# A change to a kernel

A Trainium2 kernel in raw Bass for eight cores. Each change is traced through the code before it is run; then its result is given, and at the end why.

## The inputs

From the reference program:

~~~python
D_MODEL = 1024
BATCH = 8
SEQ = 2048
DEPTH = 4
DEC_BATCH = 128
DEC_SEQ = 4
PAST_LEN = 16384
PAGE_SIZE = 128
N_AB = (DEPTH + 1) // 2
N_C = DEPTH // 2
D_POOL = D_MODEL // 2
POOL_WINDOWS = (2, 4, 8, 16)
N_POOL_GROUPS = len(POOL_WINDOWS)
POOL_GROUP = D_POOL // N_POOL_GROUPS
POOL_HIST = max(POOL_WINDOWS) - 1
D_GMLP = D_MODEL // 2
GMLP_CHUNK = 128
H_GMLP = 4
GMLP_HEAD = D_GMLP // H_GMLP
D_IN_AB = D_POOL + 2 * D_GMLP
D_MIX_AB = D_POOL + D_GMLP
D_CONV = D_MODEL
CONV_WIDTH = 31
CONV_HIST = CONV_WIDTH - 1
D_FF = 4 * D_MODEL
EPS = 1e-6
kernel_name = 'pool_gmlp_conformer_hybrid_step'
def setup_inputs(seed: int = 0) -> dict:
    key = jax.random.key(seed)
    ks = jax.random.split(key, 24)
    f32 = jnp.float32
    def nrm(k, shape, s):
        return s * jax.random.normal(k, shape, f32)
    return {
        'x_prompt': nrm(ks[0], (BATCH, SEQ, D_MODEL), 1.0),
        'x_sample': nrm(ks[1], (DEC_BATCH, DEC_SEQ, D_MODEL), 1.0),
        'state_pool': nrm(ks[2], (N_AB, DEC_BATCH, POOL_HIST, D_POOL), 1.0),
        'state_conv': nrm(ks[3], (N_C, DEC_BATCH, CONV_HIST, D_CONV), 0.5),
        'norm_mix': 1.0 + nrm(ks[4], (DEPTH, D_MODEL), 0.02),
        'norm_ffn': 1.0 + nrm(ks[5], (DEPTH, D_MODEL), 0.02),
        'norm_final': 1.0 + nrm(ks[6], (D_MODEL,), 0.02),
        'ab_w_in': nrm(ks[7], (N_AB, D_MODEL, D_IN_AB), D_MODEL ** -0.5),
        'ab_pool_w': nrm(ks[8], (N_AB, N_POOL_GROUPS, POOL_GROUP, POOL_GROUP), POOL_GROUP ** -0.5),
        'ab_pool_scale': 1.0 + nrm(ks[9], (N_AB, D_POOL), 0.02),
        'ab_ln_g': 1.0 + nrm(ks[10], (N_AB, D_GMLP), 0.02),
        'ab_ln_b': nrm(ks[11], (N_AB, D_GMLP), 0.02),
        'ab_ws': nrm(ks[12], (N_AB, H_GMLP, GMLP_CHUNK, GMLP_CHUNK), GMLP_CHUNK ** -0.5),
        'ab_bs': 1.0 + nrm(ks[13], (N_AB, H_GMLP, GMLP_CHUNK), 0.02),
        'ab_w_out': nrm(ks[14], (N_AB, D_MIX_AB, D_MODEL), D_MIX_AB ** -0.5),
        'c_w_pw1': nrm(ks[15], (N_C, D_MODEL, 2 * D_CONV), D_MODEL ** -0.5),
        'c_w_dw': nrm(ks[16], (N_C, CONV_WIDTH, D_CONV), CONV_WIDTH ** -0.5),
        'c_b_dw': nrm(ks[17], (N_C, D_CONV), 0.02),
        'c_ln_g': 1.0 + nrm(ks[18], (N_C, D_CONV), 0.02),
        'c_ln_b': nrm(ks[19], (N_C, D_CONV), 0.02),
        'c_w_pw2': nrm(ks[20], (N_C, D_CONV, D_MODEL), D_CONV ** -0.5),
        'ffn_w1': nrm(ks[21], (DEPTH, D_MODEL, D_FF), D_MODEL ** -0.5),
        'ffn_w2': nrm(ks[22], (DEPTH, D_FF, D_MODEL), D_FF ** -0.5),
    }
~~~

## The kernel

This version passes the check below. Parts that the changes do not touch are left out, as marked.

~~~python
import numpy as np
import concourse.bass as bass
import concourse.mybir as mybir
from concourse.bass_utils import run_bass_kernel_spmd
F32 = mybir.dt.float32
BF16 = mybir.dt.bfloat16
U8 = mybir.dt.uint8
AF = mybir.ActivationFunctionType
ALU = mybir.AluOpType
NCORES = 8
D = 1024
SEQ = 2048
NS = 64
NSEQ = 16
NTOK = SEQ + NS
# ... lines 16 to 19 left out
NB = 64
# ... lines 21 to 41 left out
    def up(self, key, by=1):
        self.n += by
        self.points[key] = self.n
        return self.sem, by
    def at(self, key):
        return self.sem, self.points.get(key, 0) if self.points.get("counting") else self.points[key]
# ... lines 48 to 51 left out
    def wait_ge(self, sem, val):
        if val > self.seen.get(sem.name, 0):
            self.seen[sem.name] = val
            self.e.wait_ge(sem, val)
# ... lines 56 to 64 left out
        before = self.freed.get(b)
# ... lines 66 to 71 left out
TILES = [Tile(512 * t, 512) for t in range(4)] + [Tile(SEQ, NS)]
def write_program(tables):
# ... lines 74 to 78 left out
    xT = din("xT", [D, NTOK])
    spT = din("spT", [2, 512, NSEQ, 15])
    sp_tm = din("sp_tm", [2, NSEQ, 15, 512])
    scP = din("scP", [2, 128, NB, 4, NSEQ])
    wP_d = din("wP", [2, 128, NB, ND * 8])
# ... lines 84 to 98 left out
    w_pw2_d = din("c_w_pw2", [2, D, D])
    w1_d = din("ffn_w1", [DEPTH, D, 4 * D])
    w2_d = din("ffn_w2", [DEPTH, 4 * D, D])
    yT = dout("yT", [D, NTOK])
    npp = dout("npp", [2, 512, 15])
    nps_old = dout("nps_old", [2, NSEQ, 11, 512])
    nps_new = dout("nps_new", [2, 512, NS])
    ncp = dout("ncp", [2, 128, 8, 32])
    ncs_old = dout("ncs_old", [2, NSEQ, 26, D])
    ncs_new = dout("ncs_new", [2, 128, 8, NS])
    gv = dout("gv", [2, NS, 512])
    PE, ACT, DVE, POOL, SP = (Engine(e) for e in (nc.tensor, nc.scalar, nc.vector, nc.gpsimd, nc.sync))
    def signal(name):
        return Signal(nc, name, tables.setdefault(name, {"counting": True}))
    d_const, d_blk = signal("d_const"), signal("d_blk")
    d_x = [signal("d_x%d" % i) for i in range(6)]
# ... lines 115 to 121 stand in the diff
    d_y = signal("d_y")
    ssum = signal("ssum")
    hacc, oacc = signal("hacc"), signal("oacc")
    vacc, aacc, uacc, macc, gacc, pacc, rsum = (signal(n) for n in ("vacc", "aacc", "uacc", "macc", "gacc", "pacc", "rsum"))
    sacc, cacc, conv, lsum, csum = (signal(n) for n in ("sacc", "cacc", "conv", "lsum", "csum"))
    squared, logged, rooted = signal("squared"), signal("logged"), signal("rooted")
    relued, vgelu, acopied, ugelu, vlog, vroot, pmixed = (
        signal(n) for n in ("relued", "vgelu", "acopied", "ugelu", "vlog", "vroot", "pmixed"))
    sigm, stgs, convw, convsq, meansq, silued, clog, croot = (
        signal(n) for n in ("sigm", "stgs", "convw", "convsq", "meansq", "silued", "clog", "croot"))
    warmed = signal("warmed")
    ready, added, normed, hid, xnew = (signal(n) for n in ("ready", "added", "normed", "hid", "xnew"))
    vstat, vnorm, pooledr, gpart, gated = (signal(n) for n in ("vstat", "vnorm", "pooledr", "gpart", "gated"))
    glu, built, cvcopy, cstat, cnorm, csamp = (signal(n) for n in ("glu", "built", "cvcopy", "cstat", "cnorm", "csamp"))
    halo, summed, zeroed = signal("halo"), signal("summed"), signal("zeroed")
    def sb(name, shape, dt=F32):
        return nc.alloc_sbuf_tensor(name, list(shape), dt)
    X = sb("X", [128, 8, NTOK])
    A = sb("A", [128, 8 * NTOK], BF16)
    Av = A[:].rearrange("p (c t) -> p c t", t=NTOK)
# ... lines 142 to 144 left out
    mean_b = sb("mean_b", [128, 128], BF16)
    blk8 = sb("blk8_sb", [128, 16, 8], BF16)
    eps_t, warm = sb("eps_t", [128, 1]), sb("warm", [128, 1])
    n_rt, s_rt = sb("n_rt", [128, 512]), sb("s_rt", [128, NS])
    WORKB = 40960
    work = sb("work", [128, WORKB], U8)
    psum = nc.alloc_psum_tensor("psum", [128, 8, 512], F32)
    banks = Banks()
# ... lines 153 to 183 left out
    pw2 = wview(0, [8, D], BF16)
    gluP = A[:, 0:NB * GC].rearrange("p (b s) -> p b s", s=GC)
    gsP = wview(16384, [NB, ND, NSEQ], BF16)
    gl, hs_s = wview(26624, [8, NS], F32), wview(28672, [8, NS], BF16)
    stg_s = wview(29696, [8, 4, NSEQ], BF16)
    sgs = [wview(30720 + 2048 * j, [512], F32) for j in range(2)]
    csv = wview(26624, [NB, NSEQ], F32)
# ... lines 191 to 196 left out
    Ds, rs_s = wview(20480, [8, NS], F32), wview(24576, [NS], F32)
    cvb_s, sqb_s = wview(22528, [8, NS], BF16), wview(23552, [8, NS], BF16)
# ... lines 199 to 207 left out
    PSS = 3
    def ps_mean(t):
        return 4 + 2 * (t % 2)
    def ps_sq(t):
        return 5 + 2 * (t % 2)
# ... lines 213 to 215 left out
    def late_norm(l):
        return AB_NORMS[l][4][0] if l % 2 == 0 else ("f", l, 1)
# ... lines 218 to 240 left out
    def norm_dst(key):
# ... lines 242 to 244 left out
        return Av[:, :, t.x0:t.x0 + t.n]
# ... lines 246 to 249 left out
    def x_ready(key, half=1):
        kind, l, t = key
        if kind == "f":
            return xnew.at(("p", l, t, 7))
        if kind == "y":
            return xnew.at(last_x(DEPTH, t))
        if l == 0:
            return d_x[half if t == 0 else t + 1].at("x")
        return xnew.at(last_x(l, t))
    def oct_(ap):
        return ap.rearrange("p (s q) -> p q s", q=8)
    def by8(ap):
        return ap.rearrange("p (q s) -> p q s", q=8)
    def smp(ap):
# ... lines 264 to 269 stand in the diff
    def last_x(l, t):
        return ("o", l - 1, 3, t, 7)
    def sp_program():
        xv = xT.rearrange("(c p) t -> p c t", p=128)
        for h in range(2):
            SP.e.dma_start(out=X[:, 4 * h:4 * h + 4, 0:512], in_=xv[:, 4 * h:4 * h + 4, 0:512]).then_inc(*d_x[h].up("x", 16))
        SP.e.dma_start(out=pcols[:], in_=pcols_d).then_inc(*d_const.up("pcols", 16))
# ... lines 277 to 300 left out
        for l in (1, 3):
            SP.wait_ge(*d_gl.at((l, "p")))
        SP.wait_ge(*d_old.at(3))
    def sp_ab_params(l):
        i = l // 2
        if l > 0:
            SP.wait_ge(*csum.at(("p", l - 1, 4, 7)))
        for dst, src in ((Cst, bs_d[i].partition_broadcast(128)), (maskT, maskT_d), (bdmask, bdmask_d),
                         (invcnt, invcnt_d)):
            SP.e.dma_start(out=dst, in_=src).then_inc(*d_abp.up(l, 16))
    def sp_ab(l):
        i = l // 2
        SP.e.dma_start(out=nps_old[i], in_=sp_tm[i, :, 4:15, :]).then_inc(*d_old.up(l, 16))
        SP.wait_ge(*vnorm.at((l, 3, 3)))
        SP.e.dma_start(out=lng_bc, in_=lng_d[i].partition_broadcast(128)).then_inc(*d_lnbc.up(l, 16))
        SP.e.dma_start(out=lnb_bc, in_=lnb_d[i].partition_broadcast(128)).then_inc(*d_lnbc.up(l, 16))
        SP.wait_ge(*acopied.at((l, 3, 3)))
        with nc.allow_non_contiguous_dma(reason="small rows of state and history"):
# ... lines 319 to 327 left out
        SP.e.dma_start(out=nps_new[i].rearrange("(c p) t -> p c t", p=128), in_=a_cmp).then_inc(*d_st.up((l, "s"), 16))
        SP.wait_ge(*vnorm.at((l, 4, "gv")))
        SP.e.dma_start(out=gv[i], in_=vf[:NS, 0, :]).then_inc(*d_gv.up(l, 16))
    def sp_c(l):
        i = l // 2
        SP.e.dma_start(out=ncs_old[i], in_=sc_tm[i, :, 4:30, :]).then_inc(*d_old.up(l, 16))
        SP.wait_ge(*glu.at((l, 4, 7)))
        SP.e.dma_start(out=ncs_new[i], in_=gl).then_inc(*d_gl.up((l, "s"), 16))
        SP.wait_ge(*stgs.at(l))
        SP.wait_ge(*zeroed.at((l, "new")))
        with nc.allow_non_contiguous_dma(reason="16 new columns"):
            for q in range(4):
                for ii in range(8):
                    SP.e.dma_start(out=gsP[q:128:8, ii:NB:8, 4, :],
# ... lines 342 to 350 stand in the diff
                SP.wait_ge(*cacc.at((l, 3, 7)))
            if blk == 32:
                for cc in range(8):
                    SP.wait_ge(*d_sh[cc][0].at((l, NSH - 1)))
# ... lines 355 to 360 stand in the diff
                for ii in range(8):
                    SP.e.dma_start(out=Ds[16 * ii:16 * ii + 16, :, 16 * r:16 * r + 16], in_=csv[r:128:8, ii:NB:8, :]
                                   ).then_inc(*d_sos.up(l, 16))
    def load(page, j, key, dst, src):
        POOL.e.dma_start(out=dst, in_=src).then_inc(*d_w[page][j].up(key, 16))
    def load_w1(l, q):
        p, wv = w1_page(l, q), w1_d[l].rearrange("(kc p) n -> p kc n", p=128)
# ... lines 368 to 373 left out
    def load_va(l, j):
        wv = w_in_d[l // 2].rearrange("(kc p) n -> p kc n", p=128)
        lo = 1024 if j == 0 else 0
        load(VA, j, (l, "va"), rview(VA, 4096 * j, 8, 512), wv[:, :, lo:lo + 512])
    def load_u(l):
        wv = w_in_d[l // 2].rearrange("(kc p) n -> p kc n", p=128)
        load(U, 0, (l, "u"), rview(U, 0, 8, 512), wv[:, :, 512:1024])
        load(U, 1, (l, "u"), rview(U, 4096, 4, 128), pool_w_d[l // 2].rearrange("g c d -> c g d"))
    def load_out(l):
        load(OUT, 0, (l, "out"), rview(OUT, 0, 8, D), w_out_d[l // 2].rearrange("(kc p) n -> p kc n", p=128))
    def load_pw1(l, j):
        load(PW1[j], 0, (l, "pw1"), rview(PW1[j], 0, 8, D),
             w_pw1_d[l // 2].rearrange("(kc p) n -> p kc n", p=128)[:, :, j * D:(j + 1) * D])
    def pool_program():
# ... lines 388 to 394 left out
        POOL.e.dma_start(out=blk8[:], in_=blk8_d.rearrange("p (c r) -> p c r", r=8)).then_inc(*d_blk.up("blk", 16))
        for l in range(DEPTH):
# ... lines 397 to 405 left out
            else:
                POOL.wait_ge(*silued.at((l, 3, 3)))
                load_w1(l, 0)
                POOL.wait_ge(*silued.at((l, 3, 5)))
                load_w2(l, 0)
                POOL.wait_ge(*silued.at((l, 3, 7)))
# ... lines 412 to 436 left out
    def pool_ws(l):
        i = l // 2
        if l > 0:
            POOL.wait_ge(*csum.at(("p", l - 1, 4, 7)))
        POOL.e.dma_start(out=wmT, in_=wsT_d[i].rearrange("h s t -> s h t")).then_inc(*d_ws.up(l, 16))
        POOL.e.dma_start(out=wmTs, in_=wsTs_d[i].rearrange("h s t -> s h t")).then_inc(*d_ws.up(l, 16))
    def pool_ab(l):
        if l > 0:
            POOL.wait_ge(*csum.at(("p", l - 1, 4, 7)))
        POOL.e.memset(a_ext[:, :, 0:15], 0.0).then_inc(*halo.up((l, 0)))
        for T in range(5):
# ... lines 448 to 451 left out
            for g in range(4):
# ... lines 453 to 464 left out
                for step in range(g + 1):
# ... lines 466 to 472 left out
                    POOL.e.tensor_tensor(out=sl(dst, lo, L), in0=sl(cur, lo, L), in1=sl(cur, lo - sh, L - sh), op=ALU.add
# ... lines 474 to 478 left out
    def shuffle_in(eng, j, l, c, i0, i1):
        eng.wait_ge(*glu.at((l, 3, c)))
# ... lines 481 to 484 left out
        POOL.e.dma_start(out=wPs[c % 2], in_=wP_d[l // 2, :, 8 * c:8 * c + 8, :]).then_inc(*d_wP[c % 2].up((l, c), 16))
    def pool_c(l):
# ... lines 487 to 489 left out
        POOL.wait_ge(*d_gv.at(l - 1))
        POOL.e.memset(gsP[:, :, 4, :], 0.0).then_inc(*zeroed.up((l, "new")))
        POOL.e.memset(gluP[:, :, 0:HALO], 0.0).then_inc(*zeroed.up((l, "halo")))
# ... lines 493 to 508 stand in the diff
        pe_norm(("a", 0, 0))
        for l in range(DEPTH):
            (pe_ab if l % 2 == 0 else pe_c)(l)
            pe_ffn(l)
    def pe_take(key, sig, point, b=None):
        b, before = banks.take(key, (sig, point), b)
        if before:
            PE.wait_ge(*before[0].at(before[1]))
        return b
    def pe_norm(key):
        n = TILES[key[2]].n
        b = pe_take(("n",) + key, logged, key)
        PE.wait_ge(*added.at(key))
        PE.e.matmul(psum[:, b, :n], lhsT=ones_b[:], rhs=norm_dst(key)[:, 0, :], start=True, stop=True).then_inc(*ssum.up(key))
    def mm8(out, lhs, rhs):
        for k in range(8):
            ins = PE.e.matmul(out, lhsT=lhs(k), rhs=rhs(k), start=(k == 0), stop=(k == 7), skip_group_check=True)
        return ins
    def pe_project(acc, key, w, ti):
        t = TILES[ti]
        for o in range(8):
            if ti < 4 or o == 0:
                b = pe_take(key + (o if ti < 4 else 7,), xnew, key + (o if ti < 4 else 7,))
            cols = psum[:, b, :] if ti < 4 else smp(psum[:, b, :])[:, o, :]
            ins = mm8(cols, lambda k: w[:, k, o * 128:(o + 1) * 128], lambda k: Av[:, k, t.x0:t.x0 + t.n])
            if ti < 4 or o == 7:
                ins.then_inc(*acc.up(key + (o,)))
    def pe_ffn(l):
        def hidden(q, ti):
            t, p, key = TILES[ti], w1_page(l, q), ffn_norm(l, q, ti)
            w1 = rview(p, 0, 8, 1024)
# ... lines 540 to 545 stand in the diff
                if ti < 4 or j == 0:
                    b = pe_take(("h", l, q, ti, j if ti < 4 else 7), hid, (l, q, ti, j if ti < 4 else 7))
                if j % 4 == 0:
                    PE.wait_ge(*d_w[p][j // 4].at((l, "w1", q)))
                    PE.wait_ge(*normed.at(("f", l, ti, 7)))
                cols = psum[:, b, :] if ti < 4 else smp(psum[:, b, :])[:, j, :]
                ins = mm8(cols, lambda k: w1[:, k, j * 128:(j + 1) * 128], lambda k: Av[:, k, t.x0:t.x0 + t.n])
                if ti < 4 or j == 7:
                    ins.then_inc(*hacc.up((l, q, ti, j)))
        def outer(q, ti, key=None):
# ... lines 556 to 560 left out
            for o in range(8):
                if key and o == 5:
                    pe_norm(key)
                point = ("o", l, q, ti, o if ti < 4 else 7)
                if ti < 4 or o == 0:
                    b = pe_take(point, xnew, point)
                cols = psum[:, b, :] if ti < 4 else smp(psum[:, b, :])[:, o, :]
                ins = mm8(cols, lambda k: w2[:, k, o * 128:(o + 1) * 128], lambda k: hb[:, k, :t.n])
                if ti < 4 or o == 7:
                    ins.then_inc(*oacc.up(point))
# ... lines 571 to 580 left out
        if l == DEPTH - 1:
            pe_norm(("y", l, 3))
            pe_norm(("y", l, 4))
    def pe_ab_gate(l, T):
        PE.wait_ge(*vnorm.at((l, T, 3 if T < 4 else "z")))
        for hd in range(4):
            if T < 4:
                b = pe_take(("g", l, T, hd), gpart, (l, T, hd))
                for k2 in range(4):
                    ins = PE.e.matmul(psum[:, b, 128 * k2:128 * k2 + 128], lhsT=zb[:, k2, hd * 128:(hd + 1) * 128],
                                      rhs=wmT[:, hd, :], start=(k2 == 0), stop=(k2 == 3), skip_group_check=True)
                ins.then_inc(*gacc.up((l, T, hd)))
# ... lines 593 to 595 left out
            ins = PE.e.matmul(smp(psum[:, b, :])[:, hd, :], lhsT=zb[:NS, 0, hd * 128:(hd + 1) * 128], rhs=wmTs[:, hd, :],
                              start=(hd == 0), stop=(hd == 3), skip_group_check=True)
            if hd == 3:
                ins.then_inc(*gacc.up((l, 4, 3)))
    def pe_ab_mix(l, T):
        t, pw = TILES[T], rview(U, 4096, 4, 128)
        PE.wait_ge(*d_w[U][1].at((l, "u")))
        for g in range(4):
# ... lines 604 to 606 left out
            ins = PE.e.matmul(psum[:, b, :] if T < 4 else smp(psum[:, b, :])[:, g, :], lhsT=pw[:, g, :],
                              rhs=Av[:, g, t.x0:t.x0 + t.n], start=True, stop=True, skip_group_check=True)
            ins.then_inc(*macc.up((l, T, g)))
    def pe_ab(l):
        w_v, w_a, w_u = rview(VA, 0, 8, 512), rview(VA, 4096, 8, 512), rview(U, 0, 8, 512)
        def four(acc, name, freed, T, w, mix=False):
            t = TILES[T]
            for c in range(4):
                if mix and c == 2 and T < 4:
                    pe_ab_mix(l, T - 1)
                if T < 4:
                    b = pe_take((name, l, T, c), freed, (l, T, c))
                elif c == 0:
                    b = pe_take((name, l, 4, 3), freed, (l, "cmp") if freed is acopied else (l, 4, 3))
                cols = psum[:, b, :] if T < 4 else smp(psum[:, b, :])[:, c, :]
                ins = mm8(cols, lambda k: w[:, k, c * 128:(c + 1) * 128], lambda k: Av[:, k, t.x0:t.x0 + t.n])
                if T < 4 or c == 3:
                    ins.then_inc(*acc.up((l, T, c)))
            if mix and T == 4:
                pe_ab_mix(l, 3)
        def proj(ti, key=None):
# ... lines 628 to 633 left out
        for T in range(5):
# ... lines 635 to 651 left out
            if T == 0:
                PE.wait_ge(*ready.at(("ws", l)))
                b = pe_take(("rs", l), ready, ("cst", l))
# ... lines 655 to 659 left out
    def pe_c(l):
        w_c, w_s = rview(PW1[0], 0, 8, D), rview(PW1[1], 0, 8, D)
        for ti in MIXT:
            t, h = TILES[ti], norm_dst(("c", l, ti))
            for c in range(8):
                if ti in C_NORM and c == 5:
                    pe_norm(("c", l, C_NORM[ti]))
                if ti < 4:
                    b1 = pe_take(("c", l, ti, c), glu, (l, ti, c) if ti < 3 else (l, "new", c))
                    b2 = pe_take(("s", l, ti, c), sigm, (l, ti, c))
                elif c == 0:
                    b1 = pe_take(("c", l, 4, 7), glu, (l, 4, 7))
                    b2 = pe_take(("s", l, 4, 7), sigm, (l, 4, 7))
# ... lines 673 to 677 left out
                ins = mm8(o2, lambda k: w_s[:, k, c * 128:(c + 1) * 128], lambda k: h[:, k, :])
                if ti < 4 or c == 7:
                    ins.then_inc(*sacc.up((l, ti, c)))
                ins = mm8(o1, lambda k: w_c[:, k, c * 128:(c + 1) * 128], lambda k: h[:, k, :])
                if ti < 4 or c == 7:
                    ins.then_inc(*cacc.up((l, ti, c)))
        def sums(c, pair):
            for t in pair:
                if c == 0:
                    pe_take(("lm", l, t), cnorm, (l, t, 3, "mean"), ps_mean(t))
                    pe_take(("lq", l, t), cstat, (l, t), ps_sq(t))
                PE.wait_ge(*cvcopy.at((l, t, c)))
                PE.e.matmul(psum[:, ps_mean(t), :], lhsT=mean_b[:], rhs=cvb[t % 2], start=(c == 0), stop=(c == 7),
                            skip_group_check=True)
                PE.wait_ge(*convsq.at((l, t, c)))
                PE.e.matmul(psum[:, ps_sq(t), :], lhsT=mean_b[:], rhs=sqb[t % 2], start=(c == 0), stop=(c == 7),
                            skip_group_check=True).then_inc(*lsum.up((l, t, c)))
        PE.wait_ge(*zeroed.at((l, "halo")))
        PE.wait_ge(*d_hc.at(l))
        PE.wait_ge(*d_shs.at(l))
        for blk in range(NB):
            c = blk // 8
            if blk % 8 == 0:
                PE.wait_ge(*d_sh[c][0].at((l, NSH - 1)))
# ... lines 702 to 719 stand in the diff
        def group(t, o, b=None):
            b = pe_take(("p", l, t, o), xnew, ("p", l, t, o), b)
# ... lines 722 to 738 stand in the diff
                PE.wait_ge(*convsq.at((l, "s")))
                for x, src in ((0, cvb_s), (1, sqb_s)):
                    for c in range(8):
# ... lines 742 to 755 stand in the diff
        act_squares(("a", 0, 0), 1)
        act_root(("a", 0, 0))
        for l in range(DEPTH):
            (act_ab if l % 2 == 0 else act_c)(l)
            act_ffn(l)
    def act_squares(key, half):
        t = TILES[key[2]]
        lo, hi = (4 * half, 4 * half + 4) if t.n == 512 else (0, 8)
        if half and t.n < 512:
            return
        ACT.wait_ge(*x_ready(key, half))
# ... lines 767 to 770 left out
    def act_log(key):
# ... lines 772 to 775 left out
        ACT.e.activation(out=norm_rt(key)[:, :n], in_=psum[:, banks.of[("n",) + key], :n], func=AF.Ln, scale=1.0 / D,
# ... lines 777 to 783 left out
    def act_ffn(l):
        evictions = [(q, ti, j) for q in range(4) for ti in range(5) for j in (range(8) if ti < 4 else [7])]
        for n, (q, ti, j) in enumerate(evictions):
# ... lines 787 to 789 left out
                ACT.wait_ge(*gated.at((l, 3, 3)))
            if n >= 2:
                ACT.wait_ge(*hid.at((l,) + evictions[n - 2]))
            ACT.e.activation(out=rbs[n % 2], in_=psum[:, banks.of["h", l, q, ti, j], :], func=AF.Relu
# ... lines 794 to 800 stand in the diff
                    act_squares(key, 0)
                if j == 1 or ti == 4:
                    act_squares(key, 1)
                if j == 7:
# ... lines 805 to 811 left out
    def act_ab_mix(l, T):
        t = TILES[T]
        for g in range(4):
            ACT.wait_ge(*macc.at((l, T, g)))
            ps = psum[:, banks.of["m", l, T, g], :] if T < 4 else smp(psum[:, banks.of["m", l, 4, 3], :])[:, g, :]
            ACT.e.activation(out=Av[:, g, t.x0:t.x0 + t.n], in_=ps, func=AF.Identity, scale=pc(PC_PSCALE + l // 2 * 4 + g)
                             ).then_inc(*pmixed.up((l, T, g)))
    def act_ab(l):
        ACT.wait_ge(*d_const.at("pcols"))
        def gelu_u(T):
            for c in range(4) if T < 4 else [3]:
# ... lines 823 to 827 left out
                if T < 4:
                    out, ps = u[:, c, :], psum[:, banks.of["u", l, T, c], :]
                else:
                    out, ps = u_s, smp(psum[:, banks.of["u", l, 4, 3], :])[:, 0:4, :]
                ACT.e.activation(out=out, in_=ps, func=AF.Gelu).then_inc(*ugelu.up((l, T, c)))
        for T in range(5):
# ... lines 834 to 839 left out
            for k2 in range(ns):
# ... lines 841 to 843 left out
                ACT.e.activation(out=vf[:m, k2, :], in_=psum[:m, banks.of["v", l, T, k2], :], func=AF.Gelu
# ... lines 845 to 879 left out
    def act_c(l):
        i = l // 2
        n = 0
        for ti in MIXT:
            for c in range(8) if ti < 4 else [7]:
                if ti in C_NORM:
                    key = "c", l, C_NORM[ti]
                    if c == 0:
                        if ti in (1, 2):
                            ACT.wait_ge(*cacc.at((l, ti - 1, 7)))
# ... lines 890 to 892 left out
                if n >= 2:
                    ACT.wait_ge(*glu.at(gates[n - 2]))
                ps, sg = psum[:, banks.of["s", l, ti, c], :], sgs[n % 2]
                ACT.e.activation(out=by8(sg) if ti < 4 else sg, in_=oct_(ps) if ti < 4 else ps, func=AF.Sigmoid
                                 ).then_inc(*sigm.up((l, ti, c)))
                gates = (gates if n else []) + [(l, ti, c) if ti < 3 or ti == 4 else (l, "new", c)]
# ... lines 899 to 901 left out
            if ti == 4:
                ACT.wait_ge(*glu.at((l, 4, 7)))
                ACT.e.activation(out=stg_s, in_=gl.rearrange("p c (s q) -> p c q s", q=4), func=AF.Copy
                                 ).then_inc(*stgs.up(l))
        def squares(c, pair):
            for t in pair:
                if c or t >= 2:
                    ACT.wait_ge(*lsum.at((l, t, c - 1) if c else (l, t - 2, 7)))
                ACT.e.activation(out=by8(sqb[t % 2]), in_=cv(c, t), func=AF.Square).then_inc(*convsq.up((l, t, c)))
        for blk in range(NB):
            ACT.wait_ge(*conv.at((l, blk | 1)))
            if blk >= NEV:
                ACT.wait_ge(*d_ev[blk % NEV].at((l, blk - NEV)))
            else:
# ... lines 916 to 926 stand in the diff
                ACT.wait_ge(*cnorm.at((l, t - 2, 3)))
            ACT.e.activation(out=rs[t % 2], in_=psum[:, ps_mean(t), :], func=AF.Square).then_inc(*meansq.up((l, t)))
        def roots(tiles):
            for t in tiles:
                ACT.wait_ge(*cstat.at((l, t)))
                ACT.e.activation(out=rs[t % 2], in_=rs[t % 2], func=AF.Ln, bias=eps_t[:, 0:1]).then_inc(*clog.up((l, t)))
            for t in tiles:
                ACT.wait_ge(*clog.at((l, t)))
                ACT.e.activation(out=rs[t % 2], in_=rs[t % 2], func=AF.Exp, scale=-0.5).then_inc(*croot.up((l, t)))
        def silu(t, c):
            ACT.wait_ge(*cnorm.at((l, t, c // 2)))
            ACT.e.activation(out=by8(Av[:, c, 512 * t:512 * t + 512]), in_=cv(c, t), func=AF.Silu,
                             scale=pc(PC_CLG + 8 * i + c), bias=pc(PC_CLB + 8 * i + c)).then_inc(*silued.up((l, t, c)))
        def preload(func, key):
            if len(key) > 1:
                ACT.wait_ge(*warmed.at(key[1]))
# ... lines 943 to 957 stand in the diff
        for c in range(8):
            silu(2, c)
        ACT.wait_ge(*d_sos.at(l))
        ACT.e.activation(out=sqb_s, in_=Ds, func=AF.Square).then_inc(*convsq.up((l, "s")))
        act_squares(("f", l, 0), 0)
        act_squares(("f", l, 0), 1)
        for c in range(8):
            silu(3, c)
        ACT.wait_ge(*lsum.at((l, "s")))
        b = banks.of["ls", l]
        ACT.e.activation(out=rs_s, in_=psum[:, b, 0:NS], func=AF.Square).then_inc(*meansq.up((l, "s")))
        ACT.wait_ge(*cstat.at((l, "s", "var")))
        ACT.e.activation(out=rs_s, in_=rs_s, func=AF.Ln, bias=eps_t[:, 0:1]).then_inc(*clog.up((l, "s")))
        act_log(("f", l, 0))
        ACT.wait_ge(*clog.at((l, "s")))
        ACT.e.activation(out=rs_s, in_=rs_s, func=AF.Exp, scale=-0.5).then_inc(*croot.up((l, "s")))
# ... lines 974 to 980 stand in the diff
    def dve_program():
        DVE.e.memset(ones_b[:], 1.0).then_inc(*ready.up("ones"))
        DVE.e.memset(mean_b[:], 1.0 / D).then_inc(*ready.up("mean"))
        DVE.e.memset(eps_t[:], EPS).then_inc(*ready.up("eps"))
        dve_add_chunks(("a", 0, 0))
        DVE.wait_ge(*d_const.at("pcols"))
        for c in range(8):
            dve_apply(("a", 0, 0), c)
# ... lines 989 to 995 left out
        DVE.e.tensor_tensor(out=wmT, in0=wmT, in1=maskT.unsqueeze(1).to_broadcast([128, 4, 128]), op=ALU.mult
                            ).then_inc(*ready.up(("wmT", l)))
        DVE.e.tensor_tensor(out=wmTs, in0=wmTs, in1=bdmask.unsqueeze(1).to_broadcast([64, 4, 64]), op=ALU.mult
                            ).then_inc(*ready.up(("ws", l)))
    def dve_add_chunks(key):
        sq = norm_dst(key)
        DVE.wait_ge(*squared.at(key + (8,)))
        for w in (4, 2, 1):
            if w < 4:
                DVE.wait_ge(*added.at(key + (2 * w,)))
            DVE.e.tensor_tensor(out=sq[:, 0:w, :], in0=sq[:, 0:w, :], in1=sq[:, w:2 * w, :], op=ALU.add
                                ).then_inc(*added.up(key + (w,) if w > 1 else key))
    def dve_apply(key, c):
        t = TILES[key[2]]
        out, x, r = norm_dst(key)[:, c, :], X[:, c, t.x0:t.x0 + t.n], norm_rt(key)
        if key[0] == "y":
            out = x
        DVE.wait_ge(*rooted.at(key))
        DVE.e.scalar_tensor_tensor(out=out, in0=x, scalar=pc(norm_gain(key) + c), in1=r, op0=ALU.mult, op1=ALU.mult
                                   ).then_inc(*normed.up(key + (c,)))
    def dve_add(sig, key, ti):
        t, o = TILES[ti], key[-1]
        DVE.wait_ge(*sig.at(key))
        ps = psum[:, banks.of[key], :]
# ... lines 1020 to 1023 left out
        if sig is csum:
# ... lines 1025 to 1027 left out
        DVE.e.tensor_tensor(out=x, in0=ps, in1=x, op=ALU.add).then_inc(*xnew.up(key))
    def dve_ffn(l):
        def outer(q, ti, key=None):
            if q == 0:
                DVE.wait_ge(*xnew.at(("p", l, ti, 7)))
            else:
                DVE.wait_ge(*xnew.at(("o", l, q - 1, ti, 7)))
            for o in range(8) if ti < 4 else [7]:
                if key:
                    dve_apply(key, o)
                dve_add(oacc, ("o", l, q, ti, o), ti)
        n = 0
        for q in range(4):
            for ti in range(5):
                t, key = TILES[ti], ffn_norm(l, q, ti)
                hb = hids[(5 * q + ti) % 2]
                for j in range(8) if ti < 4 else [7]:
                    DVE.wait_ge(*relued.at((l, q, ti, j)))
                    if q or ti > 1:
                        m = 5 * q + ti - 2
                        DVE.wait_ge(*oacc.at(("o", l, m // 5, m % 5, 7)))
                    DVE.e.tensor_tensor(out=hb[:, j, :] if ti < 4 else hb[:, :, :NS],
                                        in0=psum[:, banks.of["h", l, q, ti, j], :] if ti < 4 else smp(psum[:, banks.of["h", l, q, ti, j], :]),
# ... lines 1051 to 1057 stand in the diff
                        dve_add_chunks(key)
                if key and ti == 4:
                    dve_add_chunks(key)
                if q == 0 and ti == 0 and l % 2 == 0:
# ... lines 1062 to 1064 left out
                if key and ti == 4:
                    for c in range(8):
                        dve_apply(key, c)
# ... lines 1068 to 1070 left out
        if l == DEPTH - 1:
            for t in (3, 4):
                dve_add_chunks(("y", l, t))
            for t in (3, 4):
                for c in range(8):
                    dve_apply(("y", l, t), c)
    def dve_ab_gate(l, T):
        i, t = l // 2, TILES[T]
        for hd in range(4):
            DVE.wait_ge(*gacc.at((l, T, hd if T < 4 else 3)))
            DVE.wait_ge(*ready.at(("cst", l)))
            if T < 4:
                ps, cst, out = psum[:, banks.of["g", l, T, hd], :].rearrange("p (k t) -> p k t", t=128), Cst[:, hd, :], tmp
                cst, out = cst.unsqueeze(1).to_broadcast([128, 4, 128]), tmp.rearrange("p (k t) -> p k t", t=128)
                to, uu = tmp, u[:, hd, :]
            else:
                ps = smp(psum[:, banks.of["g", l, 4, 3], :])[:, hd, :].rearrange("p (s j) -> p s j", j=4)
# ... lines 1088 to 1093 left out
            DVE.e.scalar_tensor_tensor(out=out, in0=ps, scalar=pc(PC_GLG + 4 * i + hd), in1=cst, op0=ALU.mult, op1=ALU.add
# ... lines 1095 to 1098 left out
            DVE.e.tensor_tensor(out=Av[:, 4 + hd, t.x0:t.x0 + t.n], in0=to, in1=uu, op=ALU.mult
                                ).then_inc(*gated.up((l, T, hd)))
    def dve_ab_pooled(l, T):
        t = TILES[T]
        DVE.wait_ge(*uacc.at((l, T, 3)))
        for g in range(4):
            po, fin = Av[:, g, t.x0:t.x0 + t.n], fbufs[g]
# ... lines 1106 to 1123 left out
    def dve_ab(l):
        i = l // 2
        for T in range(5):
# ... lines 1127 to 1145 left out
            if T == 4:
# ... lines 1147 to 1150 left out
                DVE.e.scalar_tensor_tensor(out=vf[:m, 0, :], in0=vf[:m, 0, :], scalar=vr[:m, 0:1], in1=lnb_bc[:m, :],
                                           op0=ALU.mult, op1=ALU.add).then_inc(*vnorm.up((l, 4, "gv")))
                dve_add_chunks(keys[0])
            if T and l:
                DVE.wait_ge(*xnew.at(last_x(l, T - 1)))
# ... lines 1156 to 1162 left out
            if T == 0:
                DVE.wait_ge(*rsum.at(l))
                DVE.wait_ge(*d_abp.at(l))
                for hd in range(4):
                    DVE.e.scalar_tensor_tensor(out=Cst[:, hd, :], in0=psum[:, banks.of["rs", l], 128 * hd:128 * hd + 128],
                                               scalar=pc(PC_GLB + 4 * i + hd), in1=Cst[:, hd, :], op0=ALU.mult, op1=ALU.add
# ... lines 1169 to 1171 left out
    def dve_c(l):
# ... lines 1173 to 1175 left out
        for ti in MIXT:
            for c in range(8) if ti < 4 else [7]:
                key = ("c", l, C_NORM[ti]) if ti in C_NORM else None
                if key and c == 3:
                    dve_add_chunks(key)
                if key and c >= 6:
                    for k in range(4 * c - 24, 4 * c - 20):
                        dve_apply(key, k)
                DVE.wait_ge(*sigm.at((l, ti, c)))
                DVE.wait_ge(*cacc.at((l, ti, c)))
                ps, sg = psum[:, banks.of["c", l, ti, c], :], sgs[n % 2]
                n += 1
                if ti == 4:
                    DVE.e.tensor_tensor(out=gl, in0=smp(ps), in1=smp(sg), op=ALU.mult).then_inc(*glu.up((l, 4, c)))
                    continue
                DVE.e.tensor_tensor(out=stage[:, c, :, 64 * ti:64 * ti + 64], in0=oct_(ps), in1=by8(sg), op=ALU.mult
                                    ).then_inc(*glu.up((l, ti, c)))
                if ti == 3:
                    if c == 0:
                        DVE.wait_ge(*d_gl.at((l, "s")))
                        DVE.wait_ge(*stgs.at(l))
                    DVE.e.tensor_tensor(out=by8(gl[:, c, 0:32]), in0=oct_(ps)[:, :, 60:64], in1=by8(sg)[:, :, 60:64],
                                        op=ALU.mult).then_inc(*glu.up((l, "new", c)))
# ... lines 1199 to 1207 left out
        def copies(c, pair):
            for t in pair:
                if c or t >= 2:
                    DVE.wait_ge(*lsum.at((l, t, c - 1) if c else (l, t - 2, 7)))
# ... lines 1212 to 1221 stand in the diff
        DVE.wait_ge(*d_blk.at("blk"))
# ... lines 1223 to 1237 stand in the diff
            DVE.e.tensor_tensor(out=rs[t % 2], in0=psum[:, ps_sq(t), :], in1=rs[t % 2], op=ALU.subtract
                                ).then_inc(*cstat.up((l, t)))
        def two(g, t):
            return Dv[:, 2 * g:2 * g + 2, :, 64 * t:64 * t + 64]
        def minus_mean(t, g):
            DVE.e.tensor_tensor(out=two(g, t), in0=two(g, t),
                                in1=by8(psum[:, ps_mean(t), :]).unsqueeze(1).to_broadcast([128, 2, 8, 64]), op=ALU.subtract
                                ).then_inc(*cnorm.up((l, t, g, "mean")))
        def times_root(t, g):
            DVE.wait_ge(*croot.at((l, t)))
            DVE.wait_ge(*cnorm.at((l, t, g, "mean")))
            DVE.e.tensor_tensor(out=two(g, t), in0=two(g, t),
                                in1=by8(rs[t % 2]).unsqueeze(1).to_broadcast([128, 2, 8, 64]), op=ALU.mult
                                ).then_inc(*cnorm.up((l, t, g)))
# ... lines 1252 to 1290 stand in the diff
        DVE.wait_ge(*lsum.at((l, "s")))
        DVE.e.tensor_tensor(out=rs_s, in0=psum[:, b, NS:2 * NS], in1=rs_s, op=ALU.subtract
                            ).then_inc(*cstat.up((l, "s", "var")))
        DVE.e.tensor_tensor(out=Ds, in0=Ds, in1=psum[:, b, 0:NS].unsqueeze(1).to_broadcast([128, 8, NS]), op=ALU.subtract
                            ).then_inc(*cstat.up((l, "s", "sub")))
        DVE.wait_ge(*croot.at((l, "s")))
# ... lines 1297 to 1306 stand in the diff
    dve_program()
    pool_program()
    sp_program()
# ... lines 1310 to 1331 left out
def kernel(x_prompt, x_sample, state_pool, state_conv, norm_mix, norm_ffn, norm_final,
# ... lines 1333 to 1337 left out
    bdw = np.repeat(f(c_b_dw).reshape(2, NB, 16).transpose(2, 0, 1).reshape(16, 2 * NB), 8, axis=0)
# ... lines 1339 to 1342 left out
    wP = np.zeros((2, 16, 8, NB, ND, 8), np.float32)
    for q in range(8):
        for d in range(ND):
            for r in range(8):
                k = 30 - 8 * d - r + q
                if 0 <= k < CW:
                    wP[:, :, q, :, d, r] = w[:, k].reshape(2, NB, 16).transpose(0, 2, 1)
    wP = wP.reshape(2, 128, NB, ND * 8)
# ... lines 1351 to 1379 left out
    R = res.results
# ... lines 1381 to 1383 left out
    ncp = np.stack([R[c]["ncp"].reshape(2, 128, 8, 8, 4).transpose(0, 4, 3, 2, 1).reshape(2, 32, D)[:, 2:]
# ... lines 1385 to 1400 left out
~~~

## The check

Each version is built for the chip and then run in the instruction-level simulator with its race detector on. The run must end, and the outputs must be finite and agree with the reference within bounds. A version can fail by a data race, a semaphore race, a deadlock, NaN or inf, wrong values, a read of memory that it has not written, or a refusal by the build. The simulator fills memory that was never written with NaN and refuses most reads of bytes that still belong to an earlier tile. The race detector takes semaphore waits and drains, with what follows from them, as order. Queue order serves between TensorE's matmuls and transposes, except in the row-tile case below; on another engine it does not order a compute instruction's write after an earlier compute instruction's read, whatever the distance. It also counts as data races, when nothing orders them, two engines on one PSUM bank and 32-partition quadrant, reads included; two matmuls from different row tiles of one tiling mode into one bank and quadrant; and two Pool instructions in which different Q7 cores both read or both write the same 16 partitions, the cores being counted from each operand's start partition. A wait on an engine's compute instruction covers its earlier compute instructions. Most reads of SBUF or PSUM bytes last written under another tensor's name are refused, padding included.

## Change 1, to the kernel above

~~~diff
--- before.py
+++ after.py
@@ -115,7 +115,8 @@
     d_abp, d_ws, d_hist, d_st, d_gv, d_old = (signal(n) for n in ("d_abp", "d_ws", "d_hist", "d_st", "d_gv", "d_old"))
     d_lnbc = signal("d_lnbc")
     d_w = [[signal("d_w%d_%d" % (s, j)) for j in range(2)] for s in range(4)]
-    d_hc, d_shs, d_gl, d_pw2, d_sos = (signal(n) for n in ("d_hc", "d_shs", "d_gl", "d_pw2", "d_sos"))
+    d_hc, d_shs, d_gl, d_sos = (signal(n) for n in ("d_hc", "d_shs", "d_gl", "d_sos"))
+    d_pw2 = [signal("d_pw2_%d" % j) for j in range(3)]
     d_wP = [signal("d_wP%d" % j) for j in range(2)]
     d_sh = [[signal("d_sh%d_%d" % (c, j)) for j in range(2)] for c in range(8)]
     d_ev = [signal("d_ev%d" % j) for j in range(NEV)]
@@ -264,6 +265,8 @@
         return ap.rearrange("p (c t) -> p c t", t=NS)
     def cv(c, t):
         return Dv[:, c, :, 64 * t:64 * t + 64]
+    def pw2_part(k):
+        return (0, 0, 0, 0, 1, 1, 2, 2)[k]
     def conv_landed(eng, l, blk):
         for j in range(NEV):
             eng.wait_ge(*d_ev[j].at((l, max(b for b in range(blk + 1) if b % NEV == j))))
@@ -342,9 +345,6 @@
                                    in_=stg_s[16 * ii:16 * ii + 16, :, q, :]).then_inc(*d_shs.up(l, 16))
         for c in range(8):
             shuffle_in(SP, 0, l, c, 0, NSH)
-        SP.wait_ge(*glu.at((l, "new", 7)))
-        with nc.allow_non_contiguous_dma(reason="small state rows"):
-            SP.e.dma_start(out=ncp[i], in_=gl[:, :, 0:32]).then_inc(*d_gl.up((l, "p"), 16))
         for blk in range(NB):
             c, ii = blk // 8, blk % 8
             if blk == 0:
@@ -355,6 +355,9 @@
                     SP.wait_ge(*d_sh[cc][1].at((l, 7)))
             SP.wait_ge(*convw.at((l, blk)))
             SP.e.dma_start(out=Dv[16 * ii:16 * ii + 16, c, :, :], in_=evs[blk % NEV]).then_inc(*d_ev[blk % NEV].up((l, blk), 16))
+        SP.wait_ge(*glu.at((l, "new", 7)))
+        with nc.allow_non_contiguous_dma(reason="small state rows"):
+            SP.e.dma_start(out=ncp[i], in_=gl[:, :, 0:32]).then_inc(*d_gl.up((l, "p"), 16))
         SP.wait_ge(*csamp.at((l, "in", 1)))
         with nc.allow_non_contiguous_dma(reason="16 columns of the sample"):
             for r in range(4):
@@ -493,16 +496,18 @@
         POOL.e.dma_start(out=gsP[:, :, 0:4, :], in_=scP[i]).then_inc(*d_hc.up(l, 16))
         load_wP(l, 0)
         load_wP(l, 1)
+        pw2_v = w_pw2_d[i].rearrange("(kc p) n -> p kc n", p=128)
+        POOL.wait_ge(*cacc.at((l, 2, 7)))
+        POOL.e.dma_start(out=pw2[:, 0:4, :], in_=pw2_v[:, 0:4, :]).then_inc(*d_pw2[0].up(l, 16))
         for c in range(8):
             shuffle_in(POOL, 1, l, c, NSH, 8)
-        POOL.wait_ge(*cacc.at((l, 3, 7)))
-        pw2_v = w_pw2_d[i].rearrange("(kc p) n -> p kc n", p=128)
-        POOL.e.dma_start(out=pw2[:, 0:6, :], in_=pw2_v[:, 0:6, :]).then_inc(*d_pw2.up((l, 0), 16))
         for c in range(2, 8):
             POOL.wait_ge(*built.at((l, 8 * c - 9)))
             load_wP(l, c)
+        conv_landed(POOL, l, NB - 9)
+        POOL.e.dma_start(out=pw2[:, 4:6, :], in_=pw2_v[:, 4:6, :]).then_inc(*d_pw2[1].up(l, 16))
         conv_landed(POOL, l, NB - 1)
-        POOL.e.dma_start(out=pw2[:, 6:8, :], in_=pw2_v[:, 6:8, :]).then_inc(*d_pw2.up((l, 1), 16))
+        POOL.e.dma_start(out=pw2[:, 6:8, :], in_=pw2_v[:, 6:8, :]).then_inc(*d_pw2[2].up(l, 16))
     def pe_program():
         PE.wait_ge(*ready.at("ones"))
         PE.wait_ge(*ready.at("mean"))
@@ -540,6 +545,8 @@
             for j in range(8):
                 if key and ti < 4 and j == 7:
                     pe_norm(key)
+                if l % 2 and q == 0 and ti == 0 and j == 1:
+                    pe_norm(late_norm(l))
                 if l % 2 == 0 and q == 0 and ti == 0 and j == 4:
                     pe_ab_gate(l, 4)
                     pe_ab_mix(l, 4)
@@ -702,18 +709,18 @@
                 PE.wait_ge(*d_sh[c][1].at((l, 7)))
             if blk % 2 == 0:
                 b = pe_take(("cv", l, blk // 2), convw, (l, blk + 1), blk // 2 % 3)
-            if blk % 32 == 0:
-                pe_take(("cs", l, blk // 32), csamp, (l, "in", blk // 32), PSS)
             PE.wait_ge(*built.at((l, blk)))
             dg = dgs[blk % 3]
             for d in range(ND):
                 PE.e.matmul(psum[:, b, 256 * (blk % 2):256 * (blk % 2) + 256], lhsT=dg[:, d, :],
                             rhs=gluP[:, blk, HALO - d:GC - d], start=(d == 0), stop=(d == ND - 1), skip_group_check=True)
+            if blk % 32 == 0:
+                pe_take(("cs", l, blk // 32), csamp, (l, "in", blk // 32), PSS)
             for d in range(ND):
                 ins = PE.e.matmul(psum[:, PSS, 16 * (blk % 32):16 * (blk % 32) + 16], lhsT=dg[:, d, :],
                                   rhs=gsP[:, blk, 4 - d, :], start=(d == 0), stop=(d == ND - 1), skip_group_check=True)
             ins.then_inc(*conv.up((l, blk)))
-            if blk % 8 == 1 and c > 1:
+            if blk % 8 == 5 and c > 1:
                 sums(c - 2, (0, 1))
         sums(6, (0, 1))
         sums(7, (0, 1))
@@ -722,17 +729,33 @@
             for k in range(8):
                 if o == 0:
                     PE.wait_ge(*silued.at((l, t, k)))
-                    PE.wait_ge(*d_pw2.at((l, k // 6)))
                 ins = PE.e.matmul(psum[:, b, :], lhsT=pw2[:, k, o * 128:(o + 1) * 128],
                                   rhs=Av[:, k, 512 * t:512 * t + 512], start=(k == 0), stop=(k == 7), skip_group_check=True)
             ins.then_inc(*csum.up(("p", l, t, o)))
-        for o in range(8):
+        def four(t, bs):
+            for o in range(4):
+                pe_take(("p", l, t, o), xnew, ("p", l, t, o), bs[o])
+            for k in range(8):
+                PE.wait_ge(*silued.at((l, t, k)))
+                if t == 0:
+                    PE.wait_ge(*d_pw2[pw2_part(k)].at(l))
+                for o in range(4):
+                    ins = PE.e.matmul(psum[:, bs[o], :], lhsT=pw2[:, k, o * 128:(o + 1) * 128],
+                                      rhs=Av[:, k, 512 * t:512 * t + 512], start=(k == 0), stop=(k == 7), skip_group_check=True)
+                    if k == 7:
+                        ins.then_inc(*csum.up(("p", l, t, o)))
+        four(0, (0, 1, 2, ps_sq(0)))
+        for o in range(4, 8):
             group(0, o, o % 4)
-            sums(o, (2, 3))
+            if o > 4:
+                sums(o - 5, (2, 3))
         for o in range(8):
             group(1, o, o % 4)
-        banks.n = 0
-        for o in range(8):
+            if o < 5:
+                sums(o + 3, (2, 3))
+        four(2, (0, 1, 2, 3))
+        banks.n = 4
+        for o in range(4, 8):
             if o == 4:
                 b = pe_take(("ls", l), cstat, (l, "s", "sub"))
                 PE.wait_ge(*cvcopy.at((l, "s")))
@@ -742,14 +765,14 @@
                         ins = PE.e.matmul(psum[:, b, NS * x:NS * x + NS], lhsT=mean_b[:], rhs=src[:, c, :], start=(c == 0),
                                           stop=(c == 7), skip_group_check=True)
                 ins.then_inc(*lsum.up((l, "s")))
-            if o == 7:
+            group(2, o, o)
+        four(3, (0, 1, 2, 3))
+        for o in range(4, 8):
+            if o == 4:
                 pe_norm(("f", l, 0))
-            group(2, o)
-        for o in range(8):
             group(3, o)
         PE.wait_ge(*silued.at((l, 4, 7)))
         pe_project(csum, ("p", l, 4), pw2, 4)
-        pe_norm(("f", l, 1))
     def act_program():
         ACT.wait_ge(*ready.at("eps"))
         act_squares(("a", 0, 0), 0)
@@ -794,7 +817,7 @@
                              ).then_inc(*relued.up((l, q, ti, j)))
             if q == 0 and ti == 0 and j == 5 and l % 2 == 0:
                 act_ab_mix(l, 4)
-            if q == 0 and ti == 0 and j == 0:
+            if q == 0 and ti == 0 and j == l % 2:
                 act_root(late_norm(l))
             if key:
                 if j == 0 or ti == 4:
@@ -916,11 +939,12 @@
                 ACT.wait_ge(*glu.at((l, "new", 7)))
             ACT.e.activation(out=evs[blk % NEV], in_=psum[:, banks.of["cv", l, blk // 2], 256 * (blk % 2):256 * (blk % 2) + 256],
                              func=AF.Identity, bias=pc(PC_BDW + i * NB + blk)).then_inc(*convw.up((l, blk)))
-            if blk % 8 == 7 and blk > 8:
-                conv_landed(ACT, l, blk // 8 * 8 - 1)
-                squares(blk // 8 - 1, (0, 1))
-        conv_landed(ACT, l, NB - 1)
-        squares(7, (0, 1))
+            if blk % 8 == 1 and blk > 16:
+                conv_landed(ACT, l, blk // 8 * 8 - 9)
+                squares(blk // 8 - 2, (0, 1))
+        for c in (6, 7):
+            conv_landed(ACT, l, 8 * c + 7)
+            squares(c, (0, 1))
         def mean_square(t):
             ACT.wait_ge(*lsum.at((l, t, 7)))
             if t >= 2:
@@ -943,15 +967,17 @@
             ACT.e.activation(out=warm[:], in_=eps_t[:], func=func).then_inc(*warmed.up(key[0]))
         preload(AF.Ln, [(l, "ln")] + ([(l - 2, "silu")] if l > 1 else []))
         mean_square(0)
-        roots((0,))
         mean_square(1)
-        roots((1,))
+        roots((0, 1))
         preload(AF.Silu, [(l, "silu"), (l, "ln")])
         for c in range(8):
             silu(0, c)
         for c in range(8):
+            if c < 6 and c % 2 == 0:
+                squares(c // 2, (2, 3))
+            silu(1, c)
+        for c in range(3, 8):
             squares(c, (2, 3))
-            silu(1, c)
         mean_square(2)
         mean_square(3)
         roots((2, 3))
@@ -974,7 +1000,7 @@
         act_exp(("f", l, 0))
         for c in range(8):
             ACT.wait_ge(*cnorm.at((l, "s")))
-            ACT.e.activation(out=Av[:, c, SEQ:NTOK], in_=Ds[:, c, :], func=AF.Silu,
+            ACT.e.activation(out=Av[:, c, SEQ:NTOK], in_=Ds[:, (c + 4) % 8, :], func=AF.Silu,
                              scale=pc(PC_CLG + 8 * i + c), bias=pc(PC_CLB + 8 * i + c)).then_inc(*silued.up((l, 4, c)))
         act_squares(("f", l, 1), 0)
         act_squares(("f", l, 1), 1)
@@ -1051,7 +1077,8 @@
                                         in1=rbs[n % 2] if ti < 4 else smp(rbs[n % 2]), op=ALU.mult).then_inc(*hid.up((l, q, ti, j)))
                     n += 1
                     if q == 0 and ti == 0:
-                        dve_apply(late_norm(l), j)
+                        for c in [j] if l % 2 == 0 else [[], [], [0], [1, 2], [3], [4, 5], [6], [7]][j]:
+                            dve_apply(late_norm(l), c)
                         if j == 5 and l % 2 == 0:
                             dve_ab_gate(l, 4)
                     if key and j == 4:
@@ -1212,10 +1239,11 @@
                 DVE.e.tensor_copy(by8(cvb[t % 2]), cv(c, t)).then_inc(*cvcopy.up((l, t, c)))
         def sample_in(half):
             DVE.wait_ge(*conv.at((l, 32 * half + 31)))
-            DVE.wait_ge(*d_gl.at((l, "p")))
+            if half:
+                DVE.wait_ge(*d_gl.at((l, "p")))
             DVE.wait_ge(*d_shs.at(l))
             b = pcols[:, PC_BDW + i * NB + 32 * half:PC_BDW + i * NB + 32 * half + 32]
-            DVE.e.tensor_tensor(out=csv[:, 32 * half:32 * half + 32, :],
+            DVE.e.tensor_tensor(out=csv[:, 32 - 32 * half:64 - 32 * half, :],
                                 in0=psum[:, PSS, :].rearrange("p (b s) -> p b s", s=NSEQ),
                                 in1=b.unsqueeze(2).to_broadcast([128, 32, NSEQ]), op=ALU.add
                                 ).then_inc(*csamp.up((l, "in", half)))
@@ -1223,15 +1251,16 @@
         build(0)
         build(1)
         for blk in range(NB):
+            if blk == 32:
+                sample_in(0)
             if blk + 2 < NB:
                 build(blk + 2)
-            if blk == 32:
-                sample_in(0)
-            if blk % 8 == 7 and blk > 8:
-                conv_landed(DVE, l, blk // 8 * 8 - 1)
-                copies(blk // 8 - 1, (0, 1))
-        conv_landed(DVE, l, NB - 1)
-        copies(7, (0, 1))
+            if blk % 8 == 1 and blk > 16:
+                conv_landed(DVE, l, blk // 8 * 8 - 9)
+                copies(blk // 8 - 2, (0, 1))
+        for c in (6, 7):
+            conv_landed(DVE, l, 8 * c + 7)
+            copies(c, (0, 1))
         def variance(t):
             DVE.wait_ge(*meansq.at((l, t)))
             DVE.wait_ge(*lsum.at((l, t, 7)))
@@ -1252,39 +1281,43 @@
         def add(t, o):
             dve_add(csum, ("p", l, t, o), t)
         variance(0)
-        minus_mean(0, 0)
-        minus_mean(0, 1)
-        times_root(0, 0)
-        minus_mean(0, 2)
-        times_root(0, 1)
-        minus_mean(0, 3)
-        times_root(0, 2)
-        times_root(0, 3)
         variance(1)
+        for g in range(4):
+            minus_mean(0, g)
+        for g in range(4):
+            times_root(0, g)
+        for g in range(4):
+            minus_mean(1, g)
+            if g % 2:
+                add(0, g - 1)
+                add(0, g)
         sample_in(1)
         for g in range(4):
-            minus_mean(1, g)
-        for g in range(4):
             times_root(1, g)
-        for o in range(8):
-            copies(o, (2, 3))
-            add(0, o)
+            if g < 3:
+                copies(g, (2, 3))
+            add(0, g + 4)
+        for o in range(5):
+            copies(o + 3, (2, 3))
+            add(1, o)
         variance(2)
         variance(3)
         for g in range(4):
             minus_mean(2, g)
-            add(1, g)
+            if g < 3:
+                add(1, g + 5)
         for g in range(4):
             times_root(2, g)
-            add(1, g + 4)
         DVE.wait_ge(*d_sos.at(l))
         DVE.e.tensor_copy(cvb_s, Ds).then_inc(*cvcopy.up((l, "s")))
         for g in range(4):
             minus_mean(3, g)
+        for o in range(4):
+            add(2, o)
         for g in range(4):
             times_root(3, g)
         dve_add_chunks(("f", l, 0))
-        for o in range(8):
+        for o in range(4, 8):
             add(2, o)
         b = banks.of["ls", l]
         DVE.wait_ge(*meansq.at((l, "s")))
@@ -1297,10 +1330,11 @@
         DVE.wait_ge(*cstat.at((l, "s", "sub")))
         DVE.e.tensor_tensor(out=Ds, in0=Ds, in1=rs_s.unsqueeze(1).to_broadcast([128, 8, NS]), op=ALU.mult
                             ).then_inc(*cnorm.up((l, "s")))
-        dve_add_chunks(("f", l, 1))
         for o in range(8):
             dve_apply(("f", l, 0), o)
+        for o in range(8):
             add(3, o)
+        dve_add_chunks(("f", l, 1))
         add(4, 7)
     pe_program()
     act_program()
~~~

### Trace

1. Hunks in order.
 - `d_pw2` becomes three signals, and `pw2_part` maps k to part (0,0,0,0,1,1,2,2).
 - SP: the `ncp` DMA moves behind the 64 evictions.
 - POOL: `pw2[:, 0:4]` is loaded after `cacc (l,2,7)`, `4:6` after `conv_landed(NB - 9)`, `6:8` at the end.
 - PE ffn: on odd layers `pe_norm(late_norm(l))` moves in at j==1.
 - PE conv: the `cs` take moves behind the prompt matmuls, and `sums` runs at blk%8==5.
 - PE output: `four()` for tiles 0, 2, 3, explicit banks, `sums` spread over tiles 0 and 1, `banks.n = 4`, `group(2, o, o)`.
 - ACT: root at j==1 on odd layers, squares at blk%8==1, new order of roots and silus, `Ds[:, (c + 4) % 8, :]`.
 - DVE: late norm spread over j, `csv` halves swapped, `d_gl` waited only for half 1, new order of copies, norms and adds.

2. `pw2` loads. Each part's signal rises by 16 per layer. `four(0, ...)` waits `d_pw2[pw2_part(k)].at(l)` for k = 0, 3, 4, 5, 6, 7, so all three parts are waited before any later group reads `pw2`. The first part is bytes 0 to 8192 of `work`. Is tile 2's normalized input still read there? The wait `cacc (l,2,7)` follows tile 2's last projection matmul. The buffer definitions are left out, but the ACT wait on `cacc (l, ti - 1, 7)` for ti 1 and 2 shows two alternating buffers, with tile 3's in the other. Part 1 (8192 to 12288) waits landed evictions, which follow the convolution and so follow `cacc (l,3,7)` on PE. Nothing printed contradicts these loads.

3. `csv` swap. `csv` starts at 26624 and is 64*16*4 = 4096 bytes. Half 0 now writes blocks 32 to 63, bytes 28672 to 30720, which hold `hs_s` and `stg_s`. `gl` (26624 to 28672) is left alone, so dropping the `d_gl` wait there is sound. `stg_s` readers are closed by `d_shs.at(l)`. The last `hs_s` readers are PE matmuls ahead of `conv (l,31)`. Half 1 writes over `gl` and waits `d_gl (l,"p")`. SP issues that DMA after all `convw`, none of which needs `sample_in(1)`, so no cycle arises. Channel chunk c lands at chunk (c+4)%8 of `Ds`, and the silu reads exactly that index; bias and scale still use c. The mean and square sums run over all eight chunks. The swap agrees.

4. Convolution loop. At blk 17 ACT and DVE handle squares and copies for c = 17//8-2 = 0, with eviction 7 landed; PE's `sums(0)` comes at blk 21. At blk 25, copies(1) wait `lsum` of c = 0, produced after blk 21, which needs `built 21`. The last in-loop trip is blk 57 with c = 5 and `sums(5)` at 61; c = 6, 7 follow. At blk 32 DVE runs `sample_in(0)` before `build(34)`. It needs `conv (l,31)`, and blocks to 33 are built, so PE gets there. PE's `cs` 1 take waits `csamp (l,"in",0)`, which follows. No hang here.

5. Tiles 0 and 1. `four(0)` uses banks 0, 1, 2 and ps_sq(0) = 5. Bank 5 frees at `cstat (l,0)`, which variance(0) provides. DVE then adds (0,0) to (0,3) during `minus_mean(1, g)`. `group(0,4,0)` waits xnew (0,0); `group(0,7,3)` waits `csamp "in" 1`, issued before add (0,4). `sums(0, (2,3))` retakes bank 5 after xnew (0,3). `copies(1)` wait `lsum (l,2,0)`, which PE reaches after `group(0,5)`; ACT's `squares(0, (2,3))` precedes silu(1,0). For tile 1, copies(4) wait `lsum (l,2,3)`, which follows `group(1,0)` in bank 0, freed by xnew (0,4). `group(1,4,0)` waits xnew (1,0), already behind copies(3). The chain moves to the end of tile 1.

6. Tile 2, first half. `four(2, (0, 1, 2, 3))` waits xnew (1,4) to (1,7). DVE gives add(1,4) in the copies loop and add(1,5..7) beside `minus_mean(2, g)`. Silued (2,k) follows `times_root(2, g)`. DVE next needs `d_sos`, copies `Ds`, subtracts tile 3's means, then adds (2,0) to (2,3). All of these are reachable.

7. Tile 2, second half. The lines are `banks.n = 4`, then for o = 4: `b = pe_take(("ls", l), cstat, (l, "s", "sub"))` with no bank named, and later `group(2, o, o)` with banks 4, 5, 6, 7. Which bank does `ls` get? The body of `Banks.take` is only partly printed, but `n` is the rotating counter. In the passing code, resetting it to 0 put groups 0 to 3, then `ls`, then groups 4 to 7 on successive banks, so `ls` never shared with the groups right after it. With n = 4 the unnamed take gets bank 4 (bank 5, were the counter advanced first). Either lies among the four banks that the groups then name.

8. Following that collision. `pe_take` waits the previous holder's release. Bank 4's first holder, `lm` of tile 2, frees at `cnorm (l,2,3,"mean")`, so the `ls` take succeeds; its matmuls run and raise `lsum (l,"s")`. Then `group(2, 4, 4)` takes bank 4, whose holder is now `ls` with release `cstat (l, "s", "sub")`. PE waits there. Who raises it? DVE does, in the subtraction `Ds - psum[:, b, 0:NS]`, which stands after `for o in range(4, 8): add(2, o)`. `add(2, 4)` runs `dve_add(csum, ("p", l, 2, 4), 2)`, whose first act is `DVE.wait_ge(*sig.at(key))`, the csum of o = 4. PE raises that only at the end of `group(2, 4, 4)`. Were `ls` in bank 5, the same holds for o = 5.

9. Can another path release it? DVE issues its program in order, and the Trainium skill's PSUM page gives the vector queue as strict FIFO, so the subtraction cannot overtake `add(2, 4)`. PE's wait stands before the group's matmuls. ACT can finish `meansq (l,"s")`, since `lsum (l,"s")` was raised, but ACT never raises `cstat`. The release point sits behind its own consumer on both sides.

10. Remaining places. `four(3)` and the ffn norm at j==1 come after this point. On odd layers the spread [[],[],[0],[1,2],[3],[4,5],[6],[7]] covers all eight chunks once, after ACT's root at j==1.

11. Weighing. The early `pw2` load and the `csv` swap hold up. The wait of `group(2, 4, 4)` on `cstat (l,"s","sub")` against DVE's `add(2, 4)` is a closed cycle on every schedule in layer 1, the first convolution layer. The forecast is that PE and DVE stop there, each waiting for the other. The only reserve is the unprinted body of the bank allocator.

Verdict before the run: it deadlocks (chance of passing: 7 in 100).

### Result

The version deadlocked.

~~~text
DeadlockException: Deadlock detected!
simulate(): machine quiescent with 5 timeline(s) still parked — deadlock:
  Core 0: PE waits for DVE, DVE waits for PE.
  Core 0: PE is stuck at I-5765 (EventSemaphore, just before kernel.py:732): cstat (Sem203) is 4 and must be >= 6. DVE I-22361 (TensorTensor, kernel.py:1325) would add 1, but comes 10 instructions after I-22351, where DVE is stuck; 7 more instructions would add to it.
  Core 0: DVE is stuck at I-22351 (EventSemaphore, just before kernel.py:1054): csum (Sem170) is 20 and must be >= 21. PE I-5773 (Matmult, kernel.py:732) would add 1, but comes 8 instructions after I-5765, where PE is stuck; 45 more instructions would add to it.
  Core 0: PL is stuck at I-25592 (EventSemaphore, just before kernel.py:444): csum (Sem170) is 20 and must be >= 33. PE I-5773 (Matmult, kernel.py:732) would add 1, but comes 8 instructions after I-5765, where PE is stuck; 45 more instructions would add to it.
  Core 0: SP is stuck at I-26158 (EventSemaphore, just before kernel.py:313): csum (Sem170) is 20 and must be >= 33. PE I-5773 (Matmult, kernel.py:732) would add 1, but comes 8 instructions after I-5765, where PE is stuck; 45 more instructions would add to it.
  Core 0: ACT is stuck at I-18694 (EventSemaphore, just before kernel.py:996): cstat (Sem203) is 4 and must be >= 5. DVE I-22361 (TensorTensor, kernel.py:1325) would add 1, but comes 10 instructions after I-22351, where DVE is stuck; 7 more instructions would add to it.
~~~

## Trying a fix

Step 8 found it. PE's `cstat` 4 against 6 is `group(2, 4, 4)` retaking the `ls` bank; DVE's `csum` 20 against 21 is `add(2, 4)`. `ls` needs a bank unused until its release; moving the groups to 5, 6, 7, 0 supplies that and leaves the counter alone.

~~~diff
--- before.py
+++ after.py
@@ -766,5 +766,5 @@
                                           stop=(c == 7), skip_group_check=True)
                 ins.then_inc(*lsum.up((l, "s")))
-            group(2, o, o)
+            group(2, o, (o + 1) % 8)
         four(3, (0, 1, 2, 3))
         for o in range(4, 8):
~~~

Banks 5, 6 and 7 are released by tile 2's variance and tile 3's means and variance, bank 0 by `add(2, 0)`; DVE reaches all of these before `add(2, 4)`. `four(3)` waits for `add(2, 7)` on bank 0, which is harmless. `pe_norm` likely takes bank 5, free after `add(2, 4)`, before `croot` needs its sum. The unprinted allocator and hidden races in the reordered tail remain the risk, a moderate one. Chance of passing: 82 in 100.

The patched version passed the check.

The run confirms that taking groups 4 to 7 of tile 2 in banks 5, 6, 7 and 0 cures the deadlock, and that nothing behind it fails the check; the patched version was not run on a chip. That `pe_norm` lands on bank 5 rests on the left-out `Banks.take`, as "likely" says. With the patch the first bank of `four(3, ...)` now waits for `add(2, 7)`, where `add(2, 0)` would have released it.

## Why change 1 failed

The deciding rule comes from the code: a bank's next taker waits for its holder's release, so that release must not stand behind a wait for what the taker, or its engine after it, has yet to do. Before the change one rotating counter served these takes, and groups 4 to 7 fell on other banks than `ls`. A chip would hang too: these are real semaphore waits, the Trainium skill calls the vector queue strict FIFO, and its hang guide names unsatisfiable waits as a cause.

The trace in hindsight. The forecast was right. Steps 7 and 8 decided it, and step 9 closed the other paths.

Step 7 is false in "then groups 4 to 7 on successive banks". In the passing code `pe_norm(("f", l, 0))` takes a bank at o == 7, so with one bank per take groups 4 to 6 get 5 to 7, the norm gets 0 and group 7 gets 1. The conclusion about `ls` stands.

Step 7's choice between bank 4 and 5 rested on the left-out `Banks.take`; the result settles 4, since PE stops before the group of o = 4. Step 2's tile buffers also rested on left-out definitions; the patched version's pass fits its reading of them.

Step 2 is false in "for k = 0, 3, 4, 5, 6, 7": with t == 0 the loop calls that wait for every k from 0 to 7. Its conclusion that all three parts are waited stands. Step 8's "first holder" is only the holder just before `ls`, since `ps_mean(0)` is also 4 and tile 0's means held that bank earlier.

To carry over. When a change names PSUM banks by hand beside takes from a rotating counter, list the bank of each take and check that the holder's release does not stand behind a wait for the next taker's result, or for anything that the taker's engine issues after it.
